# A change to a kernel

A Trainium2 kernel in raw Bass. Each change is traced through the code before it is run; then its result is given, and at the end why.

## The inputs

From the reference program:

~~~python
D_MODEL = 1024
BATCH = 1
SEQ = 256
DEPTH = 1
CHUNK = 64
Q_BLOCK = 128
N_MEM = 256
EPS = 1e-6
HG_HEADS = 4
HG_DK = 128
HG_DV = 128
HG_WIDTH = HG_HEADS * HG_DK
FOX_HEADS = 8
FOX_DH = 64
FOX_WIDTH = FOX_HEADS * FOX_DH
MEM_HEADS = 4
MEM_DH = 128
MEM_WIDTH = MEM_HEADS * MEM_DH
N_BRANCH = 3
D_FF = 2816
CONV_W = 3
IN_SPLITS = (HG_WIDTH, HG_WIDTH, HG_WIDTH, HG_WIDTH,
             FOX_WIDTH, FOX_WIDTH, FOX_WIDTH, FOX_HEADS,
             MEM_WIDTH, N_BRANCH * D_MODEL)
IN_COLS = 4 * HG_WIDTH + 3 * FOX_WIDTH + FOX_HEADS + MEM_WIDTH + N_BRANCH * D_MODEL
HEAD_DIM = 64
N_DIFF_HEADS = (D_MODEL // 2) // (2 * HEAD_DIM)
N_DIL_HEADS = (D_MODEL // 2) // HEAD_DIM
DIFF_WIDTH = N_DIFF_HEADS * 2 * HEAD_DIM
DIL_WIDTH = N_DIL_HEADS * HEAD_DIM
MIX_WIDTH = DIFF_WIDTH + DIL_WIDTH
D_FF_2 = 256 * ((8 * D_MODEL // 3 + 255) // 256)
DILATED_CONFIGS = ((128, 1), (512, 4), (2048, 16))
NUM_BUCKETS = 32
MAX_DISTANCE = 2048
_drawn_inputs = setup_inputs
def setup_inputs(seed=0):
    out = dict(first_inputs(seed))
    for name, value in second_inputs(seed + 1).items():
        if name != "x":
            out[name + "_2"] = value
    return out
def setup_inputs(seed=0):
    import zlib
    import numpy as np
    out = dict(_drawn_inputs(seed))
    spreads = {}
    factors = {'norm_mix_g': 3.459,
     'norm_mem_g': 8.0,
     'hgrn_lb_logits': 8.0,
     'hgrn_norm_g': 6.749,
     'fox_f_bias': 3.678,
     'fox_q_norm_g': 8.0,
     'fox_k_norm_g': 8.0,
     'mem_q_norm_g': 8.0,
     'mem_k_norm_g': 8.0,
     'norm_ffn_g': 11.135,
     'ffn_conv_b': 15.35,
     'ffn1_norm_2': 10.194,
     'lambda_q1_2': 200.0,
     'lambda_k2_2': 200.0,
     'ffn2_norm_2': 30.248,
     'mix_norm_2': 8.0,
     'lambda_k1_2': 64.0,
     'lambda_q2_2': 3.655,
     'subln_gain_2': 64.0,
     'rel_bias_2': 24.784}
    for name, (base, spread) in spreads.items():
        noise = np.random.default_rng([zlib.crc32(name.encode()), seed]).standard_normal(out[name].shape)
        drawn = base * np.exp(spread * noise) if base else spread * noise
        out[name] = __import__('jax').numpy.asarray(drawn.astype(out[name].dtype))
    for name, factor in factors.items():
        out[name] = (out[name] * factor).astype(out[name].dtype)
    return out
~~~

## The kernel

This version passes the check below. Parts that the changes do not touch are left out, as marked.

~~~python
import concourse.bass as bass
from concourse import mybir
from concourse.alu_op_type import AluOpType as ALU
from contextlib import ExitStack
F32 = mybir.dt.float32
F32R = mybir.dt.float32r
U8 = mybir.dt.uint8
I32 = mybir.dt.int32
ACT = mybir.ActivationFunctionType
AXX = mybir.AxisListType.X
EPS = 1e-6
ROOT = 1024 ** -0.5
# ... lines 13 to 17 left out
C_ID, C_TRI, C_CM = 0, 128, 256
# ... lines 19 to 39 left out
        before = self.free[b]
# ... lines 41 to 46 left out
        self.sem, self.n = sem, 0
# ... lines 48 to 71 left out
def weight_plan(I):
# ... lines 73 to 83 left out
    branches = [[(("br", bi, u), block(I[name], 0, 512, 512 * u, 512)) for u in range(2)]
                for bi, name in enumerate(("w_br_hgrn", "w_br_fox", "w_br_mem"))]
    plan += branches[0][:1]
    plan += [(("mk", u), cols(I["mem_kv_w"], 256 * u)) for u in range(2)]
    plan += row_halves("mv", I["mem_kv_w"], 512)
# ... lines 89 to 93 left out
        base = 0 if x == "a" else 1536
        for u in range(2):
            plan += [((n + x, u), cols(w_in2, base + a + 256 * u)) for n, a in (("q", 0), ("k", 512))]
        plan += row_halves("v" + x, w_in2, base + 1024)
    plan += wide_units(4, I["w_out_2"])
    plan += ffn_plan(2, I["ffn2_w_gate_2"], 0, I["ffn2_w_up_2"], 0, I["ffn2_w_down_2"])
    return plan
def v3(x):
    return x.rearrange("p (t n) -> p t n", t=2)
def heads(x, n):
    return x.rearrange("p (h d) -> p h d", h=n)
def build(nc, plan, I, out):
    ctx = ExitStack()
    with ctx:
        def sb(name, n, dt=F32, parts=128):
            return ctx.enter_context(nc.sbuf_tensor(name, [parts, n], dt))
        def sem(name):
            return ctx.enter_context(nc.semaphore(name))
        NR, NS = 3, 3
        raw = [sb(f"raw{i}", 2048) for i in range(NR)]
        C, VT, masks, F2 = sb("C", 512), sb("VT", 112), sb("masks", 6 * 32, U8), sb("F2", 256)
        Wh = sb("Wh", 64 + 2048 * NS, F32R)
        sm, RB = sb("sm", 704), sb("RB", 256)
        Wl = sb("Wl", 64 + 2048 * NS, F32R)
        wh, wl = ([w[:, 64 + 2048 * i:2112 + 2048 * i] for i in range(NS)] for w in (Wh, Wl))
        hT = sb("hT", 4096, F32R)
        hTh, hTl = hT[:, 0:2048], hT[:, 2048:4096]
        yTh, yTl = sb("yTh", 1024, F32R), sb("yTl", 1024, F32R)
        X, Hn = sb("X", 2048), sb("Hn", 2048)
        XT = sb("XT", 2048)
        diag, ones = sb("diag", 256), sb("ones", 144)[:, 0:128]
        FP = sb("FP", 112 + 6144)
        GT, BIGT = FP[:, 0:112], FP[:, 112:6256]
        HG = sb("HG", 5 * 1024)
        Am, Ax = sb("Am", 1024), sb("Ax", 512)
        Iv, Sg, Vt, Vm = sb("Iv", 1024), sb("Sg", 1024), sb("Vt", 1024), sb("Vm", 1024)
# ... lines 130 to 135 stand in the diff
        used = [0]
        def small(n):
            used[0] += n
            assert used[0] <= 704
            return sm[:, used[0] - n:used[0]]
        raw_in = [sem(f"raw_in{i}") for i in range(NR)]
        first_in = [sem(f"first_in{p}") for p in range(len(PIECES))]
        w1_in = [sem(f"w1_in{p}") for p in range(2)]
        x_in, c_in, vt_in, fb_in, lam_in, masks_in, mem_in, mt_in, gain_in, bias_in, out_st = (
            sem(n) for n in ("x_in", "c_in", "vt_in", "fb_in", "lam_in", "masks_in", "mem_in", "mt_in", "gain_in",
                             "bias_in", "out_st"))
        ff_hi, ff_lo, x0_hi = sem("ff_hi"), sem("ff_lo"), sem("x0_hi")
        xt_hi, xt_lo, mt_hi, mt_lo = (sem(n) for n in ("xt_hi", "xt_lo", "mt_hi", "mt_lo"))
        w0_hi, w0_lo, w1_hi, w1_lo = (sem(n) for n in ("w0_hi", "w0_lo", "w1_hi", "w1_lo"))
        ps_full = [sem(f"ps_full{b}") for b in range(8)]
        ps_free = [sem(f"ps_free{b}") for b in range(8)]
        w_hi, w_lo, turn_hi, down_done, half_done = (sem(n) for n in ("w_hi", "w_lo", "turn_hi", "down_done", "half_done"))
        turn_lo_half = sem("turn_lo_half")
        rstd_made, diag_made, ones_set = (sem(n) for n in ("rstd_made", "diag_made", "ones_set"))
        sq_made, ones_rounded = sem("sq_made"), sem("ones_rounded")
        rows_joined, rows_made = sem("rows_joined"), sem("rows_made")
        a_seq, v_seq, p_seq = sem("a_seq"), sem("v_seq"), sem("p_seq")
        f_sig, q_sig, q_made, g_sig, g_made = (sem(n) for n in ("f_sig", "q_sig", "q_made", "g_sig", "g_made"))
        am_clear, near_placed = sem("am_clear"), sem("near_placed")
        lb_sub, lb_exp, steps_set = sem("lb_sub"), sem("lb_exp"), sem("steps_set")
        lam_mul, lam_sum, lam_exp, lam_made = (sem(n) for n in ("lam_mul", "lam_sum", "lam_exp", "lam_made"))
        f_made, k_made, f_ln = (sem(n) for n in ("f_made", "k_made", "f_ln"))
        dec_sub, dec_exp, dec_mul = (sem(n) for n in ("dec_sub", "dec_exp", "dec_mul"))
        ch_sub, ch_exp, ch_mul = (sem(n) for n in ("ch_sub", "ch_exp", "ch_mul"))
        ho_sq, ho_sum, ho_rs, ya_made = (sem(n) for n in ("ho_sq", "ho_sum", "ho_rs", "ya_made"))
        lg_neg, lg_abs, lg_exp, lg_one, lg_ln, lf_made = (
            sem(n) for n in ("lg_neg", "lg_abs", "lg_exp", "lg_one", "lg_ln", "lf_made"))
        sums_kept, sums_in, fox_made = (sem(n) for n in ("sums_kept", "sums_in", "fox_made"))
# ... lines 169 to 174 stand in the diff
        mrg_fox, mrg_all, m_hi = (sem(n) for n in ("mrg_fox", "mrg_all", "m_hi"))
        cross_made, up_made, act_made = (sem(n) for n in ("cross_made", "up_made", "act_made"))
        cv_in, cv_out, ff_act, ff_y, y_hi, y_lo = (sem(n) for n in ("cv_in", "cv_out", "ff_act", "ff_y", "y_hi", "y_lo"))
        fin_sq, fin_hn, fin_rs, fin_a, fin_v = (sem(n) for n in ("fin_sq", "fin_hn", "fin_rs", "fin_a", "fin_v"))
        fin_pre, fin_root = sem("fin_pre"), sem("fin_root")
        ident = C[:, C_ID:C_ID + 128]
        tri = C[:, C_TRI:C_TRI + 128]
        cm = C[:, C_CM:C_CM + 256]
        def col(name, i=0):
            return VT[:, ROWS[name] + i:ROWS[name] + i + 1]
        Q, K, G, E0, E1 = (HG[:, 1024 * j:1024 * j + 1024] for j in range(5))
        E = (E0, E1)
        forget_own, forget_keys = Iv, (Vm[:, :], G)
        forget_sums = nc.dram_tensor("forget_sums", [8, 256], F32).ap()
        QA, KA = BIGT[:, 4096:5120], BIGT[:, 5120:6144]
        QB, KB = Q, K
        ROW = (slice(0, 64), slice(64, 128))
        first = BIGT[:, :].rearrange("p (k n) -> p k n", n=768)
        first_h, first_l = (w[:, 0:8 * STEP].rearrange("p (k n) -> p k n", n=STEP) for w in (Wh, Wl))
        gate_columns = GT[:, 48:112].rearrange("p (k n) -> p k n", n=8)
        merged, times = BIGT[:, 0:2048], K[:, 0:256]
        OA = Sg
        PT2 = PT + [Hn[:, 512 * j:512 * j + 512] for j in range(4)]
        lam4, lamp = Ax[:, 0:256], Ax[:, 256:384]
        final_gain = Q
        scratch_p, scratch_v = (small(16), small(16)), (small(16), small(16))
        stat = [(small(4), small(2)) for _ in range(5)]
        mstat = (small(4), small(2))
        fb = small(8)
        lbm, lbe, lb, omlb = small(4), small(8), small(4), small(4)
        lams, lam = small(2), small(1)
        c01, hoss, hoy = small(4), small(8), small(8)
        ffx, ffa = small(16), small(16)
        mn1, den1, rden = small(24), small(24), small(24)
        hss, hy, mss, my = small(32), small(32), small(16), small(16)
        mnA, denA, rA, rB = small(32), small(32), small(16), small(8)
# ... lines 211 to 221 left out
        U = {key: i for i, (key, _) in enumerate(plan)}
# ... lines 223 to 225 left out
        unit_end = {}
        turn_no, first_half = {}, {}
        half_count = [0]
        def full(key):
            return ps_full[at[key][0]], at[key][1]
        def free(key):
            return ps_free[at[key][0]], at[key][2]
        def emptied(key):
            return ps_free[at[key][0]], 1
        def gate_unit(u):
            return U[("gate", u // 2), u % 2]
        def raw_ready(i):
            return raw_in[i % NR], 16 * (i // NR)
        def width(i):
            return plan[i][1]
        def hT_at(k):
            return hTh[:, k * 256:k * 256 + 256], hTl[:, k * 256:k * 256 + 256]
        def x_first(k):
            return first[:, k, 0:256]
        def mem_turned(k):
            return XT[:, k * 256:k * 256 + 256]
        def w_first(k):
            return first[:, k, 256:768]
        def x_split(k):
            return (xt_hi, k) if k else (x0_hi, 1)
        def first_split(k, part, unit):
            return (unit, k // 4 + 1) if k % 4 == 3 else (part, k + 1 - k // 4)
        def first_done(k, part, unit):
            return (unit if k % 4 == 3 else part), 1
        def hT_both(k):
            return hT[:, :].rearrange("p (s n) -> p s n", s=2)[:, :, k * 256:k * 256 + 256]
        def sums(key):
            t = ps[:, 512 * at[key][0]:512 * at[key][0] + 1024].rearrange("p (m s n) -> p m s n", m=2, s=2)
            return t[:, :, 0, :], t[:, :, 1, :]
        def up_no(key):
            return 22 * key[1] + 2 * key[2] + key[3]
        def up_key(n):
            return "up", n // 22, n // 2 % 11, n % 2
        def crossed_out(n):
            return Am[:, n % 2 * 512:n % 2 * 512 + 512]
        def rows_no(key):
# ... lines 267 to 272 stand in the diff
            return yT_at(k) if k < 4 else hT_at(k - 4)
        def turned(a, i):
            return PT[i % 2] if a == 0 else PT[i // 2 % 2] if i < 8 else PT2[i % 6]
        def values_at(a, i):
            return i + 1 if a == 0 else 13 + i // 2 if i < 8 else 9 + i
        def combined(h):
            return Hn[:, 1024 + 512 * (h % 2):1536 + 512 * (h % 2)]
        def x_ready(k, p):
            if k in (1, 4):
                return free(("out", k, p // 2, 1))
            return free(("acc", k - 2, 3 if p > 1 else 1))
        def gain_col(g, k):
            return GT[:, 8 * g + k:8 * g + k + 1]
        def cuts(a, i):
            return ((0, 256), (256, 512)) if not a and i >= 8 else ((0, 128), (128, 384))
        def blocks(a, i):
            return [(0, 0), (1, 0), (0, 1), (1, 1)] if not a and i >= 8 else [(0, 0), (1, 0), (1, 1)]
        def shares_at(a, i):
            return i + 1 if a == 0 else i + 5
        def attended(a):
            return (mn1, den1, 0) if a == 0 else (mnA, denA, 12)
        def by_token(n):
            return RB[:, :].unsqueeze(1).to_broadcast([128, n, 256])
        def pe_program(pe):
            W, T = Banks(0, 1), Banks(2, 3, 4, 5)
            WF, UP = Banks(0, 1, 6, 7), Banks(0, 6)
            def take(key, b, filled=True):
                before = tiles.take(key, b, filled)
                if before:
                    pe.wait_ge(ps_free[b], before)
                return bank[b]
            def weights(i):
                pe.wait_ge(w_lo, i + 1)
            def three(o, lw, rw, ks, first, last, ready=None):
                (lh, ll), (rh, rl) = lw, rw
                for k in ks:
                    for j, (l, r) in enumerate(((lh, rh), (lh, rl), (ll, rh))):
# ... lines 310 to 331 left out
            def left(src, m):
                return (lambda k: src(k)[0][:, m * 128:m * 128 + 128], lambda k: src(k)[1][:, m * 128:m * 128 + 128])
            def right(src):
                return (lambda k: src(k)[0], lambda k: src(k)[1])
            def rows_out(key, banks, mid=None):
# ... lines 337 to 344 left out
                ins.then_inc(ps_full[b], 1)
                unit_end[i] = full(key)
            def crossed_rows(key, banks, mid=None):
                i = U[key]
                for m in range(2):
# ... lines 350 to 356 left out
                    narrow(t, weight_left(i, 256, m * 128)[1], EIGHT, True).then_inc(ps_full[b], 1)
                    if m == 0 and mid:
                        mid()
                unit_end[i] = full(key + (1,))
# ... lines 361 to 363 left out
            def up_each(*keys):
                for key in keys:
# ... lines 366 to 372 left out
                    ins.then_inc(ps_full[b], 1)
                    unit_end[U[key]] = full(key)
            def up_both(*keys):
# ... lines 376 to 383 left out
                for j in range(2):
# ... lines 385 to 387 left out
                    ins.then_inc(ps_full[bs[j]], 1)
                    unit_end[U[keys[j]]] = full(keys[j])
            def toks_out(key, banks, src=hT_at, ready=None, mid=None):
# ... lines 391 to 393 left out
                for m in range(2):
                    ins = three(t[:, m * 256:m * 256 + 256], left(src, m), weight_right(i, 256), EIGHT, True, True,
# ... lines 396 to 398 left out
                ins.then_inc(ps_full[b], 1)
                unit_end[i] = full(key)
            def toks_halves(name, banks, mids):
                bs = [banks.take(), banks.take()]
                for r in range(2):
                    i = U[name, r]
                    weights(i)
                    for m in range(2):
                        t = bank[bs[m]] if r else take((name, m), bs[m])
                        ins = three(t[:, :], left(hT_at, m), weight_wide(i, r), EIGHT[4 * r:4 * r + 4], r == 0, r == 1)
                        if r:
                            ins.then_inc(ps_full[bs[m]], 1)
                        elif m == 1:
                            ins.then_inc(half_done, 1)
                            half_count[0] += 1
                            unit_end[i] = (half_done, half_count[0])
                        if (r, m) in mids:
                            mids[r, m]()
                unit_end[i] = full((name, 1))
            def turn(key, src, p, n, split=True):
# ... lines 419 to 422 left out
                for q in range(4):
                    k, m = 2 * p + q // 2, q % 2
                    ins = pe.transpose(t[:, q * 128:q * 128 + 128], src[:, m * n + k * 128:m * n + k * 128 + 128], ident)
                ins.then_inc(ps_full[b], 1)
# ... lines 427 to 432 left out
            def spread(k):
# ... lines 434 to 439 left out
                pe.matmul(t[:, 0:256], onesr[:, :], DL[:, :], start=False, stop=True).then_inc(ps_full[b], 1)
            def norm_pair(key0, key1, k):
# ... lines 442 to 444 left out
                def part(j, ks, first, last):
                    for m in range(2):
# ... lines 447 to 450 left out
                        if last:
                            ins.then_inc(ps_full[bs[j][m]], 1)
                for half, ks in enumerate((EIGHT[4:], EIGHT[:4])):
                    for j in range(2):
# ... lines 455 to 466 left out
                        if half:
                            unit_end[U[keys[j]]] = full(keys[j] + (1,))
            def up_pair(keys, k):
# ... lines 470 to 479 left out
                def lows(j, ks, last):
# ... lines 481 to 483 left out
                    if last:
                        ins.then_inc(ps_full[bs[j]], 1)
                        unit_end[U[keys[j]]] = full(keys[j])
# ... lines 487 to 506 left out
            def first_products(k, x, w, begin, end):
                for m in range(2):
                    for c, (a, z) in enumerate(edge):
                        ins = pe.matmul(ts[m][c][:, 0:z - a], x[:, m * 128:m * 128 + 128], w[:, k, a:z], start=begin, stop=end)
                        if end:
                            ins.then_inc(ps_full[bs[c][m]], 1)
# ... lines 513 to 525 left out
            unit_end[U["hg", 0]] = unit_end[U["hg", 1]] = full(("hg", 1, 1))
            i, b = U["hf", 0], T.take()
            t = take(("hf", 0), b)
            for m in range(2):
                for n, ks in enumerate((EIGHT[0:4], EIGHT[4:8])):
# ... lines 531 to 533 left out
            ins.then_inc(ps_full[b], 1)
            unit_end[i] = full(("hf", 0))
# ... lines 536 to 540 left out
            def own_products():
# ... lines 542 to 549 left out
                ins.then_inc(ps_full[b], 1)
            def level_products(n):
# ... lines 552 to 559 left out
                ins.then_inc(ps_full[b], 1)
            def cross_products():
# ... lines 562 to 567 left out
                ins.then_inc(ps_full[b], 1)
            def hgrn_out():
                for m in range(2):
# ... lines 571 to 583 left out
                    ins.then_inc(ps_full[6 + m], 1)
# ... lines 585 to 599 left out
            pe.matmul(t[:, 0:128], diag[:, 0:128], tri, start=True, stop=True)
            pe.matmul(t[:, 128:256], diag[:, 0:128], ones[:, :], start=True, stop=False)
            pe.matmul(t[:, 128:256], diag[:, 128:256], tri, start=False, stop=True).then_inc(ps_full[b], 1)
            def mem_scores(i):
                b, u, c = T.take(), (i - 8) // 2, (i - 8) * 256
                t = take(("s", 0, i), b)
                if i % 2 == 0:
                    pe.wait_ge(*free(("ht", "mq", u)))
                    pe.wait_ge(*free(("ht", "mk", u)))
                for m in range(2):
                    x, z = cuts(0, i)[m]
                    ins = pe.matmul(t[:, x:z], G[:, c + m * 128:c + m * 128 + 128], Am[:, c:c + z - x], start=True, stop=True)
                ins.then_inc(ps_full[b], 1)
            def pair_scores(a, i):
                bs = [T.take(), T.take()]
                ts = [take(("s", a, i + j), bs[j]) for j in range(2)]
                if a == 0:
                    if i % 4 == 0:
                        pe.wait_ge(*free(("ht", "fq", i // 4)))
                        pe.wait_ge(*free(("ht", "fk", i // 4)))
                elif i % 4 == 0:
                    pe.wait_ge(rows_made, i // 2 + 2)
                (q, k), c = ((QA, KA) if a and i < 8 else (Q, K)), i % 8 // 2 * 256
                for m in range(2):
                    x, z = cuts(a, i)[m]
                    for j in range(2):
                        ins = pe.matmul(ts[j][:, x:z], q[ROW[j], c + m * 128:c + m * 128 + 128], k[ROW[j], c:c + z - x],
                                        start=True, stop=True)
                        if m == 1:
                            ins.then_inc(ps_full[bs[j]], 1)
            def turns(a, i):
                b = T.take()
                t = take(("t", a, i), b)
                if a and i < 8:
                    pe.wait_ge(comb_made, i + 1)
                    src = combined(i // 2)
# ... lines 636 to 641 stand in the diff
                ins.then_inc(ps_full[b], 1)
            def values(a, i):
                h = MAPS2[i][1]
                ob = bank[OBANK["diff", h]]
                take(("do", h), OBANK["diff", h], False)
                if h == 0:
                    for m in range(2):
                        pe.wait_ge(*free(("va", m)))
                pe.wait_ge(*free(("t", a, i)))
                for m in range(2):
                    js = [(j, kb) for j, (m2, kb) in enumerate(blocks(a, i)) if m2 == m]
                    for x, (j, kb) in enumerate(js):
                        ins = pe.matmul(ob[:, m * 128:m * 128 + 128], turned(a, i)[:, j * 128:j * 128 + 128],
                                        Vt[:, kb * 512 + h * 128:kb * 512 + h * 128 + 128],
                                        start=x == 0, stop=x == len(js) - 1)
                ins.then_inc(pv_done, 1)
            def pair_values(a, i):
                h = i if a == 0 else i - 8
                v, key = (Vt, ("fo", h // 4)) if a == 0 else (Vm, ("bo", h // 4))
                if h % 4 == 0:
                    take(key, 6 + h // 4, False)
                    turn_no[key] = len(turn_no) + 1
                    for m in range(2):
                        pe.wait_ge(*free(("fv" if a == 0 else "vb", m)))
                o = bank[6 + h // 4][:, h // 2 % 2 * 256:h // 2 % 2 * 256 + 256]
                for j in range(2):
                    pe.wait_ge(*free(("t", a, i + j)))
                for kb, c in enumerate((slice(0, 256), slice(256, 384))):
                    for j in range(2):
                        x = kb * 512 + (h + j) * 64
                        ins = pe.matmul(o[64 * j:64 * j + 64, 128 * kb:256], v[:, x:x + 64], turned(a, i + j)[:, c],
                                        start=kb == 0, stop=kb == 1)
                        if kb == 1:
                            ins.then_inc(pv_done, 1)
            def mem_values(i):
                h = i - 8
                if h % 2 == 0:
                    take(("mo", h // 2), 6 + h // 2, False)
                    turn_no["mo", h // 2] = len(turn_no) + 1
                    pe.wait_ge(*free(("mv", 1)))
                pe.wait_ge(*free(("t", 0, i)))
                for kb in range(2):
                    ins = pe.matmul(bank[6 + h // 2][:, h % 2 * 256:h % 2 * 256 + 256],
                                    Vm[:, kb * 512 + h * 128:kb * 512 + h * 128 + 128],
                                    turned(0, i)[:, kb * 256:kb * 256 + 256], start=kb == 0, stop=kb == 1)
# ... lines 687 to 699 left out
            def head_turn(name, u, src):
                pe.wait_ge(h_made, HEADS.index((name, u)) + 1)
                turn(("ht", name, u), src, u, 512, False)
            def branch(bi, u, m, src, ready=None):
                i, b = U["br", bi, u], W.take()
                t = take(("br", bi, u, m), b)
                if m == 0:
                    weights(i)
                three(t[:, :], left(src, m), weight_wide(i, 0), EIGHT[:4], True, True, ready).then_inc(ps_full[b], 1)
                unit_end[i] = full(("br", bi, u, m))
            def merged_turn(p):
                t = take(("mg", p), 6 + p % 2)
                pe.wait_ge(mrg_all, p // 2 * 2 + 2)
                for q in range(4):
                    x = p // 2 * 1024 + q % 2 * 512 + (p % 2 * 2 + q // 2) * 128
                    ins = pe.transpose(t[:, q * 128:q * 128 + 128], merged[:, x:x + 128], ident)
                ins.then_inc(ps_full[6 + p % 2], 1)
# ... lines 717 to 742 left out
            toks_halves("mv", W, {(0, 1): lambda: head_turn("mk", 0, E1), (1, 0): lambda: (mem_scores(8), mem_scores(9))})
# ... lines 744 to 767 left out
            def stretch(key, t, m, ks):
                ins = three(t[:, :], left(yhT_at, m), weight_wide(U[key], key[3]), ks, ks[0] == 0, ks[-1] == 7)
                if ks[-1] == 7:
                    ins.then_inc(ps_full[at["out", key[1], key[2], m][0]], 1)
                if m == 1 and ks[-1] == 7:
                    unit_end[U[key]] = full(("out", key[1], key[2], 1))
                elif m == 1 and ks[-1] == 3:
                    ins.then_inc(half_done, 1)
                    half_count[0] += 1
                    unit_end[U[key]] = (half_done, half_count[0])
# ... lines 778 to 796 left out
            for n, ks in enumerate(((4, 5), (6, 7))):
# ... lines 798 to 814 left out
            def ffn(f, k, k_next):
                for j in range(11):
# ... lines 817 to 823 left out
                    if 1 <= j < (9 if k_next is None else 10):
# ... lines 825 to 828 left out
                        unit_end[U["down", f, j - 1]] = (down_done, 10 * f + j)
# ... lines 830 to 836 left out
                unit_end[U["down", f, 9]] = (down_done, 10 * f + 10)
                down_begin(f, 10)
                for n in (2, 3, 0, 1):
                    down_part(f, 10, n).then_inc(ps_full[acc[n]], 1)
# ... lines 841 to 844 left out
                unit_end[U["down", f, 10]] = full(("acc", f, 1))
            def last_units(f):
# ... lines 847 to 850 left out
                unit_end[U["down", f, 8]] = (down_done, 10 * f + 9)
# ... lines 852 to 855 left out
                down_part(f, 10, 2).then_inc(ps_full[acc[2]], 1)
                down_part(f, 10, 0).then_inc(ps_full[acc[0]], 1)
                down_part(f, 9, 3)
                down_part(f, 10, 3).then_inc(ps_full[acc[3]], 1)
                down_part(f, 9, 1).then_inc(ps_full[acc[1]], 1)
                unit_end[U["down", f, 9]] = full(("acc", f, 1))
                b0 = UP.take()
                for h in range(2):
                    b = b0 + h
                    t = take(("last", h), b)
                    down_part(f, 10, 1, t, 256 * h, 256).then_inc(ps_full[b], 1)
# ... lines 867 to 877 left out
            crossed_rows(("kb", 0), W, mid=lambda: step(1, None, None, [5]))
            step(1, None, 7)
            crossed_rows(("qb", 1), W, mid=lambda: step(1, 8, None, [7]))
            crossed_rows(("kb", 1), W, mid=lambda: (turns(1, 8), step(1, 10)))
# ... lines 882 to 901 left out
            for n, ks in enumerate(((4, 5), (6, 7))):
# ... lines 903 to 907 left out
        def act_program(act):
            seq = Count(a_seq)
            hi_next = [0]
            def hi_to(i):
                while hi_next[0] <= min(i, NU - 1):
# ... lines 913 to 915 left out
                    if j >= NS:
                        act.wait_ge(*unit_end[j - NS])
                    act.wait_ge(*raw_ready(j))
                    act.activation(wh[j % NS][:, 0:n], raw[j % NR][:, 0:n], ACT.Copy).then_inc(w_hi, 1)
# ... lines 920 to 959 left out
            def gained_hi(ks, g, src, made):
                for k in ks:
                    act.activation(hTh[:, k * 256:k * 256 + 256], src(k), ACT.Copy, scale=gain_col(g, k)).then_inc(made, 1)
            def norm_turns(k, hold):
# ... lines 964 to 966 left out
                act.wait_ge(*unit_end[hold])
# ... lines 968 to 972 left out
            for n, ks in enumerate(PIECES):
# ... lines 974 to 998 left out
            for m in range(2):
                for c in range(2):
                    act.wait_ge(*free(("hg", m, c)))
                act.activation(P[m][:, :], Sg[:, m * 512:m * 512 + 512], ACT.Sigmoid).then_inc(g_sig, 1)
# ... lines 1003 to 1044 left out
            for u in range(12):
# ... lines 1046 to 1070 left out
                elif u == 10:
                    for m in range(2):
                        act.wait_ge(*full(("ho", m)))
                        act.activation(P[m][:, :], bank[6 + m][:, :], ACT.Square).then_inc(ho_sq, 1)
# ... lines 1075 to 1084 left out
            def head_norm(name, u, src, dst, sq):
                toks_scaled(v3(dst)[:, :, u * 256:u * 256 + 256], (name, u), src)
# ... lines 1087 to 1105 left out
            def exps(a, i):
# ... lines 1107 to 1114 left out
                for m in range(2):
                    x, z = cuts(a, i)[m]
                    c = slice(2 * i + m, 2 * i + m + 1)
                    act.activation(P[i % 2][:, x:z], t[:, x:z], ACT.Exp, bias=mn[:, c], scale=-1.0,
# ... lines 1119 to 1130 left out
            for u, keys in enumerate(forget_keys):
# ... lines 1132 to 1151 left out
            act.wait_ge(*unit_end[U["mq", 1]])
# ... lines 1153 to 1163 left out
            begin(("br", 0, 0))
# ... lines 1165 to 1170 left out
            begin(("mv", 0))
            begin(("mv", 1))
            half_scaled(Vm, "mv", 0, mrs)
            exps(0, 8)
            exps(0, 9)
            half_scaled(Vm, "mv", 1, mrs)
            begin(("br", 0, 1))
            act.wait_ge(*unit_end[U["mv", 1]])
# ... lines 1179 to 1182 left out
            begin(("br", 1, 0))
            begin(("br", 1, 1))
            for p in range(2):
                values_hi(("mo", p), values_at(0, 9 + 2 * p), hTh[:, 1024:2048], p)
            def merged_hi(p):
                h = (hTh if p > 1 else yTh)[:, p % 2 * 512:p % 2 * 512 + 512]
                act.wait_ge(*full(("mg", p)))
                act.wait_ge(*unit_end[U["br", 1, 1] if p > 1 else U["br", 0, 1]])
                act.activation(h, bank[6 + p % 2][:, :], ACT.Copy).then_inc(m_hi, 1)
            begin(("br", 2, 0))
            begin(("br", 2, 1))
# ... lines 1194 to 1198 left out
            def project(k):
# ... lines 1200 to 1204 left out
                act.wait_ge(*unit_end[U["wo", k, 1, 0] - 1])
# ... lines 1206 to 1223 left out
            def ffn(f, k, yT_free, k_next):
                for j in range(11):
                    n = 11 * f + j
                    keys = (("up", f, j, 0), ("up", f, j, 1))
                    c, g = P[j % 2], PT[j % 2]
# ... lines 1229 to 1266 left out
                    if j >= 2:
                        act.wait_ge(*unit_end[U["down", f, j - 2]])
                    elif j == 0:
                        act.wait_ge(*unit_end[yT_free])
                    act.activation(yTh[:, j % 2 * 512:j % 2 * 512 + 512], g[:, :], ACT.Copy).then_inc(y_hi, 1)
                if k_next is not None:
# ... lines 1273 to 1275 left out
                    act.wait_ge(*unit_end[U["down", f, 9] - 1])
# ... lines 1277 to 1311 left out
            begin(("kb", 0))
            keep_rows(("kb", 0), 0)
            keep_rows(("kb", 0), 1)
# ... lines 1315 to 1321 left out
            begin(("kb", 1))
            keep_rows(("kb", 1), 0)
            exps(1, 10)
            exps(1, 11)
            keep_rows(("kb", 1), 1)
# ... lines 1327 to 1331 left out
            act.wait_ge(*unit_end[U["down", 1, 10]])
# ... lines 1333 to 1339 left out
            act.wait_ge(*unit_end[U["vb", 1]])
# ... lines 1341 to 1375 left out
        def dve_program(dve):
            seq = Count(v_seq)
            lo_next = [0]
            def lo_to(i):
                while lo_next[0] <= min(i, NU - 1):
# ... lines 1381 to 1384 left out
                    dve.tensor_tensor(wl[j % NS][:, 0:n], raw[j % NR][:, 0:n], wh[j % NS][:, 0:n].bitcast(F32),
                                      ALU.subtract).then_inc(w_lo, 1)
            def lo_half(j, part):
# ... lines 1388 to 1392 left out
                dve.tensor_tensor(wl[j % NS][:, c], raw[j % NR][:, c], wh[j % NS][:, c].bitcast(F32),
# ... lines 1394 to 1405 left out
            def turn_lo_gained(key, p, g):
                dve.wait_ge(turn_hi, turn_no[key])
                for j in range(2):
                    c = slice(p * 512 + j * 256, p * 512 + j * 256 + 256)
                    dve.scalar_tensor_tensor(out=hTl[:, c], in0=bank[at[key][0]][:, j * 256:j * 256 + 256],
# ... lines 1411 to 1426 left out
            def norm_end(k):
# ... lines 1428 to 1432 left out
                for m, c in enumerate(halves):
                    dve.tensor_scalar(DH[:, c], ident, y[:, m:m + 1], None, ALU.mult).then_inc(*seq.next())
                dve.wait_ge(*seq.now())
                for m, c in enumerate(halves):
                    dve.scalar_tensor_tensor(out=DL[:, c], in0=ident, scalar=y[:, m:m + 1], in1=DH[:, c].bitcast(F32),
# ... lines 1438 to 1463 left out
                    dve.tensor_tensor(d[:, m, :], t[:, m, :], v3(crossed_out(n))[:, m, :],
                                      ALU.add).then_inc(*emptied((key, key + ("x",))[m]))
            def rows_scaled(dst, key, scale=None):
                o, i = v3(dst), v3(bank[at[key][0]][:, :])
                dve.wait_ge(*full(key))
                if scale is None:
                    ins = dve.tensor_tensor(o, i, by_token(2), ALU.mult)
                else:
                    ins = dve.scalar_tensor_tensor(out=o, in0=i, scalar=scale, in1=by_token(2), op0=ALU.mult, op1=ALU.mult)
                ins.then_inc(*emptied(key))
            def gained_lo(ks, g, src, hi_made, made):
                for k in ks:
                    c = slice(k * 256, k * 256 + 256)
                    dve.wait_ge(hi_made, k + 1)
                    dve.scalar_tensor_tensor(out=hTl[:, c], in0=src(k), scalar=gain_col(g, k), in1=hTh[:, c].bitcast(F32),
                                             op0=ALU.mult, op1=ALU.subtract).then_inc(made, 1)
            dve.wait_ge(first_in[0], 16)
            dve.tensor_scalar(hTh[:, 0:256], x_first(0), gain_col(0, 0), None, ALU.mult).then_inc(x0_hi, 1)
            dve.tensor_copy(first_h[:, :, 512:STEP], gate_columns).then_inc(ff_hi, 1)
            for k in EIGHT:
                c = slice(k * 256, k * 256 + 256)
                dve.wait_ge(*x_split(k))
                dve.scalar_tensor_tensor(out=hTl[:, c], in0=x_first(k), scalar=gain_col(0, k), in1=hTh[:, c].bitcast(F32),
                                         op0=ALU.mult, op1=ALU.subtract).then_inc(xt_lo, 1)
                dve.wait_ge(*first_split(k, w0_hi, w_hi))
                dve.tensor_tensor(first_l[:, k, 0:512], w_first(k), first_h[:, k, 0:512].bitcast(F32),
                                  ALU.subtract).then_inc(*first_done(k, w0_lo, w_lo))
                if k == 0:
                    dve.wait_ge(ff_hi, 1)
                    dve.tensor_tensor(first_l[:, :, 512:STEP], gate_columns, first_h[:, :, 512:STEP].bitcast(F32),
                                      ALU.subtract).then_inc(ff_lo, 1)
            for p in range(2):
                c = slice(p * 1024, p * 1024 + 1024)
                dve.wait_ge(*((w_hi, 3) if p else (w1_hi, 1)))
                dve.tensor_tensor(wl[2][:, c], raw[2][:, c], wh[2][:, c].bitcast(F32),
                                  ALU.subtract).then_inc(*((w_lo, 1) if p else (w1_lo, 1)))
# ... lines 1500 to 1505 stand in the diff
            for u in range(2):
                rows_scaled(E0[:, u * 512:u * 512 + 512], ("hf", u))
            lo_to(U["hi", 0])
            for m in range(2):
                s = Sg[:, m * 512:m * 512 + 512]
                dve.wait_ge(g_sig, m + 1)
                dve.tensor_tensor(s, s, P[m][:, :], ALU.mult).then_inc(g_made, 1)
            for u in range(2):
                begin(("hq", u))
                s = Q[:, u * 512:u * 512 + 512]
                rows_scaled(s, ("hq", u))
                dve.wait_ge(q_sig, u + 1)
                dve.tensor_tensor(s, s, E1[:, u * 512:u * 512 + 512], ALU.mult).then_inc(q_made, 1)
            L0, L1 = VT[:, ROWS["lb"]:ROWS["lb"] + 4], VT[:, ROWS["lb"] + 4:ROWS["lb"] + 8]
            dve.wait_ge(vt_in, 16)
            dve.tensor_tensor(lbm, L0, L1, ALU.max).then_inc(*seq.next())
            dve.wait_ge(*seq.now())
            dve.tensor_tensor(lbe[:, 0:4], L0, lbm, ALU.subtract).then_inc(lb_sub, 1)
            dve.tensor_tensor(lbe[:, 4:8], L1, lbm, ALU.subtract).then_inc(lb_sub, 1)
            dve.wait_ge(lb_exp, 1)
            dve.tensor_tensor(lbm, lbe[:, 0:4], lbe[:, 4:8], ALU.add).then_inc(*seq.next())
            dve.wait_ge(*seq.now())
            dve.reciprocal(lbm, lbm).then_inc(*seq.next())
            dve.wait_ge(*seq.now())
            dve.tensor_tensor(lb, lbe[:, 0:4], lbm, ALU.mult).then_inc(*seq.next())
            dve.wait_ge(*seq.now())
            dve.tensor_scalar(omlb, lb, -1.0, 1.0, ALU.mult, ALU.add).then_inc(*seq.next())
            dve.wait_ge(lam_mul, 2)
            dve.tensor_reduce(lams, lamp.rearrange("p (a b) -> p a b", a=2), AXX, ALU.add).then_inc(lam_sum, 1)
            dve.wait_ge(*seq.now())
            for h in range(4):
                z = E0[:, h * 256:h * 256 + 256]
                if h % 2 == 0:
                    dve.wait_ge(f_sig, h // 2 + 1)
                dve.tensor_scalar(z, z, omlb[:, h:h + 1], lb[:, h:h + 1], ALU.mult, ALU.add).then_inc(*seq.next())
            begin(("hi", 0))
# ... lines 1542 to 1608 left out
            def hgrn_sums():
                for m in range(2):
                    dve.wait_ge(ho_sq, m + 1)
                    dve.tensor_reduce(hoss[:, 4 * m:4 * m + 4], heads(P[m][:, :], 4), AXX, ALU.add).then_inc(ho_sum, 1)
            def hgrn_scaled():
                dve.wait_ge(ho_rs, 1)
                dve.wait_ge(g_made, 2)
                for m in range(2):
                    s = Sg[:, m * 512:m * 512 + 512]
                    dve.tensor_tensor(heads(P[m][:, :], 4), heads(bank[6 + m][:, :], 4),
# ... lines 1619 to 1621 left out
                    dve.tensor_tensor(s, s, P[m][:, :], ALU.mult).then_inc(ya_made, 1)
# ... lines 1623 to 1654 left out
            def shares(a, i):
# ... lines 1656 to 1659 left out
                for m in range(2):
                    x, z = cuts(a, i)[m]
                    dve.tensor_scalar(P[i % 2][:, x:z], P[i % 2][:, x:z], r[:, c + m:c + m + 1], None,
                                      ALU.mult).then_inc(*((share_made, 1) if m else seq.next()))
            def combine(h):
# ... lines 1665 to 1671 left out
                for m in range(2):
                    x, z = cuts(1, i)[m]
                    dve.scalar_tensor_tensor(out=combined(h)[:, x:z], in0=P[1][:, x:z], scalar=c[:, m:m + 1], in1=P[0][:, x:z],
# ... lines 1675 to 1682 left out
            def guards(a, i):
# ... lines 1684 to 1686 left out
                for m in range(2):
                    x, z = cuts(a, i)[m]
# ... lines 1689 to 1696 left out
            def copies(a, i):
                key = ("t", a, i)
                n = 128 * len(blocks(a, i))
# ... lines 1700 to 1706 left out
            def gated(bi, u, half):
                p = 2 * u + half
                key = ("br", bi, u, half)
# ... lines 1710 to 1767 left out
            begin(("br", 0, 0))
# ... lines 1769 to 1777 left out
            begin(("mv", 0))
            begin(("mv", 1))
# ... lines 1780 to 1785 left out
            for p in range(2):
                turn_lo_part(("fo", p), hTh, hTl, p)
            begin(("br", 0, 1))
# ... lines 1789 to 1796 left out
            begin(("br", 1, 0))
# ... lines 1798 to 1801 left out
            begin(("br", 1, 1))
            for p in range(2):
                turn_lo_part(("mo", p), hTh[:, 1024:2048], hTl[:, 1024:2048], p)
            gated(1, 1, 1)
            def merged_lo(p):
                h, l = (x[:, p % 2 * 512:p % 2 * 512 + 512] for x in ((hTh, hTl) if p > 1 else (yTh, yTl)))
                dve.wait_ge(m_hi, p + 1)
                dve.tensor_tensor(l, bank[6 + p % 2][:, :], h.bitcast(F32), ALU.subtract).then_inc(*emptied(("mg", p)))
            begin(("br", 2, 0))
            gated(2, 0, 0)
            gated(2, 0, 1)
            begin(("br", 2, 1))
# ... lines 1814 to 1840 left out
            def ffn(f, k, scale, k_next):
                for j in range(11):
                    n = 11 * f + j
                    ka, kv = ("up", f, j, 0), ("up", f, j, 1)
                    c, g = P[j % 2], PT[j % 2]
# ... lines 1846 to 1952 left out
            begin(("kb", 0))
            diff_out(2)
            join_rows(K[:, 0:512], ("kb", 0))
# ... lines 1956 to 1970 left out
            begin(("kb", 1))
            join_rows(K[:, 512:1024], ("kb", 1))
# ... lines 1973 to 1993 left out
            for p in range(2):
                turn_lo_part(("bo", p), hTh, hTl, p)
# ... lines 1996 to 2045 left out
        def pool_program(pool):
# ... lines 2047 to 2103 left out
            def head_scaled(name, u, src, y, n):
                v = v3(src)[:, :, u * 256:u * 256 + 256].rearrange("p t (h d) -> p t h d", d=n)
# ... lines 2106 to 2121 left out
                head_scaled("fk", u, E1, hy, 64)
            head_rstd(mss[:, 0:8], my[:, 0:8], 128, ("mq", 1))
            for u in range(2):
                head_scaled("mq", u, E0, my, 128)
            for u in range(2):
                head_rstd(mss[:, 8 + 4 * u:12 + 4 * u], my[:, 8 + 4 * u:12 + 4 * u], 128, ("mk", u))
                head_scaled("mk", u, E1, my, 128)
            for p in range(4):
                d = merged[:, p * 512:p * 512 + 512]
                pool.wait_ge(*free(("br", 1, p // 2, p % 2)))
                pool.tensor_tensor(d, d, BIGT[:, 2048 + p * 512:2048 + p * 512 + 512], ALU.add).then_inc(mrg_fox, 1)
            pool.wait_ge(oa_sum, 1)
            rstd(oass, oay, 128)
            pool.wait_ge(*seq.now())
            va = OA[:, :].rearrange("p (a d) -> p a d", d=128)
            pool.tensor_tensor(va, va, oay.unsqueeze(2).to_broadcast([128, 8, 128]), ALU.mult).then_inc(oa_done, 1)
        def sp_program(sp):
            def load(i):
                if i >= NR + 2:
                    sp.wait_ge(w_lo, i - NR + 1)
                sp.dma_start(raw[i % NR][:, 0:width(i)], I["units"][i, :, 0:width(i)]).then_inc(raw_in[i % NR], 16)
            for n, ks in enumerate(PIECES):
                c = slice(112 + ks[0] * 768 if n else 0, 880 + ks[-1] * 768)
                sp.dma_start(FP[:, c], I["first"][:, c]).then_inc(first_in[n], 16)
            for p in range(2):
                c = slice(p * 1024, p * 1024 + 1024)
                sp.dma_start(raw[2][:, c], I["units"][2, :, c]).then_inc(w1_in[p], 16)
            load(3)
            load(4)
            sp.dma_start(v3(X[:, :]), I["x"][0].rearrange("(t p) n -> p t n", p=128)).then_inc(x_in, 16)
            sp.dma_start(C[:, :], I["const"]).then_inc(c_in, 16)
            sp.dma_start(VT[:, 0:NROWS], I["columns"]).then_inc(vt_in, 16)
            sp.dma_start(lam4, I["lambdas"]).then_inc(lam_in, 16)
            sp.dma_start(fb, I["forget_bias"]).then_inc(fb_in, 16)
            sp.dma_start(masks[:, :], I["masks"]).then_inc(masks_in, 16)
            for i in range(5, NU):
# ... lines 2158 to 2163 stand in the diff
                sp.dma_start(out[0, 0:128, nh * 512:nh * 512 + 512],
                             Hn[:, nh * 512:nh * 512 + 512]).then_inc(out_st, 16)
            sp.wait_ge(fin_v, 1)
            sp.dma_start(out[0, 128:256, 0:512], Hn[:, 1024:1536]).then_inc(out_st, 16)
            sp.wait_ge(out_st, 64)
        blk = ctx.enter_context(nc.Block())
        blk.tensor(pe_program)
        blk.scalar(act_program)
        blk.vector(dve_program)
        blk.gpsimd(pool_program)
        blk.sync(sp_program)
def constants():
    import numpy as np
    p = np.arange(128)
    c = np.zeros((128, 512), np.float32)
    c[:, C_ID:C_ID + 128] = np.eye(128)
    c[:, C_TRI:C_TRI + 128] = p[:, None] <= p[None, :]
    c[:, C_CM + 128:C_CM + 256] = np.where(p[None, :] <= p[:, None], 0.0, BIG)
    m = np.zeros((128, 6, 32), np.float32)
    s, t = p[:, None] % 32, p[None, :32]
    m[:, 0, :] = s == t
    for n, b in enumerate(HALVES[:5]):
        m[:, n + 1, :] = (s // (2 * b) == t // (2 * b)) & (s // b % 2 == 0) & (t // b % 2 == 1)
    d = 128 + p[:, None] - np.arange(256)[None, :]
    far = np.minimum(31, 16 + (np.log(np.maximum(d, 1) / 16) / np.log(128.0) * 16).astype(np.int64))
    row = np.where(d < 0, -1, np.where(d < 16, d, far))
    times = (d <= 128) * 1 + (d % 4 == 0) + (d % 16 == 0)
    log_times = np.where((d < 0) | (times == 0), 0.0, np.log(np.maximum(times, 1)))
    return c, m.reshape(128, 192).astype(np.uint8), row, times, log_times.astype(np.float32)
def laid_out(inputs):
    import numpy as np
    I = {name: np.asarray(a) for name, a in inputs.items()}
    c, masks, row, times, log_times = constants()
    weights = weight_plan(I)
    plan = [(key, w.shape[0] // 128 * w.shape[1]) for key, w in weights]
    units = np.zeros((len(plan), 128, 2048), np.float32)
    for i, (_, w) in enumerate(weights):
# ... lines 2201 to 2240 left out
~~~

## The check

Each version is built for the chip and then run in the instruction-level simulator with its race detector on. The run must end, and the outputs must be finite and agree with the reference within bounds. A version can fail by a data race, a semaphore race, a deadlock, NaN or inf, wrong values, a read of memory that it has not written, or a refusal by the build. The simulator fills memory that was never written with NaN and refuses most reads of bytes that still belong to an earlier tile.

## Change 1, to the kernel above

~~~diff
--- before.py
+++ after.py
@@ -130,6 +130,7 @@
         P = [sb(f"P{i}", 512) for i in range(2)]
         PT = [sb(f"PT{i}", 512) for i in range(2)]
         Near = PT[0][:, 0:256]
+        identr = sb("identr", 128, F32R)
         onesr, DH, DL = sb("onesr", 128, F32R), sb("DH", 256, F32R), sb("DL", 256, F32R)
         ps = ctx.enter_context(nc.psum_tensor("ps", [128, 4096], F32))
         bank = [ps[:, 512 * i:512 * i + 512] for i in range(8)]
@@ -169,6 +170,7 @@
         lf_clear = sem("lf_clear")
         mem_sq, mem_rs, gate_sig = (sem(n) for n in ("mem_sq", "mem_rs", "gate_sig"))
         h_sq, h_sum, h_made = (sem(n) for n in ("h_sq", "h_sum", "h_made"))
+        ident_made, shares_in = sem("ident_made"), sem("shares_in")
         guard, pv_done, comb_made, share_made = sem("guard"), sem("pv_done"), sem("comb_made"), sem("share_made")
         bias_neg, bias_made = sem("bias_neg"), sem("bias_made")
         oa_sq, oa_sum, oa_done, sub_made = (sem(n) for n in ("oa_sq", "oa_sum", "oa_done", "sub_made"))
@@ -267,6 +269,8 @@
             return "ab".index(key[0][1]) * 4 + key[1] * 2 + "qk".index(key[0][0])
         def kept(key):
             return (Am, E1)[rows_no(key) % 2]
+        def shares_turned(i):
+            return hTl[:, 1024 + i % 2 * 512:1536 + i % 2 * 512]
         def yT_at(k):
             return yTh[:, k * 256:k * 256 + 256], yTl[:, k * 256:k * 256 + 256]
         def yhT_at(k):
@@ -636,6 +640,15 @@
                 else:
                     pe.wait_ge(share_made, shares_at(a, i))
                     src = P[i % 2]
+                if not a and i in (8, 9):
+                    pe.wait_ge(ident_made, 1)
+                    pe.wait_ge(shares_in, 16 * (i - 7))
+                    src = shares_turned(i)
+                    for j, (m, kb) in enumerate(blocks(a, i)):
+                        o = cuts(a, i)[m][0] + kb * 128
+                        ins = pe.transpose(t[:, j * 128:j * 128 + 128].bitcast(F32R), src[:, o:o + 128], identr[:, :])
+                    ins.then_inc(ps_full[b], 1)
+                    return
                 for j, (m, kb) in enumerate(blocks(a, i)):
                     o = cuts(a, i)[m][0] + kb * 128
                     ins = pe.transpose(t[:, j * 128:j * 128 + 128], src[:, o:o + 128], ident)
@@ -1500,6 +1513,7 @@
             lo_next[0] = 3
             lo_to(U["hq", 0])
             dve.wait_ge(c_in, 16)
+            dve.tensor_copy(identr[:, :], ident).then_inc(ident_made, 1)
             norm_end(0)
             lo_to(U["hq", 1])
             spread_out(0)
@@ -2158,6 +2172,11 @@
                 if i == gate_unit(0):
                     sp.dma_start(v3(Hn[:, :]), I["mem"][0].rearrange("(t p) n -> p t n", p=128)).then_inc(mem_in, 16)
                     sp.dma_start(XT[:, :], I["mem_turned"]).then_inc(mt_in, 16)
+                if i == U["br", 1, 1] + NR:
+                    sp.wait_ge(*unit_end[U["mv", 1]])
+                    for p in (8, 9):
+                        sp.wait_ge(share_made, shares_at(0, p))
+                        sp.dma_start(shares_turned(p).bitcast(F32), P[p % 2][:, :]).then_inc(shares_in, 16)
                 load(i)
             for n, nh in enumerate((1, 0)):
                 sp.wait_ge(fin_a, n + 1)
~~~

### Trace

1. The hunks in order.
 - SBUF: `identr`, [128,128] F32R.
 - Semaphores `ident_made` and `shares_in`.
 - Helper `shares_turned(i)`: i=8 gives hTl columns 1024:1536, i=9 gives 1536:2048.
 - PE `turns`: for a=0, i in (8, 9), waits on `ident_made` 1 and `shares_in` 16 or 32, then four F32R transposes from hTl into PSUM.
 - DVE: a copy of `ident` into `identr` after `c_in`.
 - SP: before load(U["br",1,1]+3), waits for `mv` 1, then for p=8, 9 a wait on `share_made` and a DMA from P[p%2] to hTl, both incrementing `shares_in` by 16.

2. Space, in fp32 words per partition. raw 6144, C 512, VT 112, masks 48 and F2 256 give 7072. Wh 6208, sm 704, RB 256 and Wl 6208 bring 20448. hT 4096, yTh/yTl 2048, X and Hn 4096, and XT 2048 bring 32736. diag and ones 400, FP 6256, HG 5120, Am and Ax 1536, and Iv/Sg/Vt/Vm 4096 bring 50144. P and PT 2048 and onesr/DH/DL 640 bring 52832, which is 211,328 bytes. `identr` adds 512: 211,840. The Trainium skill's usable figure is about 208 KiB. It fits by about 1,000.

3. `identr`. The DVE writes all 128 columns after `dve.wait_ge(c_in, 16)` and increments `ident_made` once; the PE waits for 1. No other name covers these bytes. The 0/1 values survive any rounding. Closed.

4. Operand legality. The DMA runs F32 to F32 because of `.bitcast(F32)`, so it is no cast on an SP queue. Source and destination are 128 x 512 in SBUF. The transposes take F32R data and F32R identity with output viewed as F32R, so the dtypes match. Does the transpose round? Transposes write the input dtype uncast, so exactness is expected. Whether the builder objects to F32R bytes placed by an F32 DMA, the Trainium skill does not say; this remains a small doubt.

5. Who owns hTl 1024:2048? Before: `toks_halves("mv", ...)` reads hT_at(k) for all k, and `unit_end[i] = full((name, 1))` marks its end; SP waits on `unit_end[U["mv", 1]]`, and matmuls complete in order. The program for PE is traced first, so the entry exists. After: `turn_lo_part(("mo", p), ..., hTl[:, 1024:2048], p)` writes these columns. Its high part uses `values_at(0, 9)` = 10 for p=0, a `pv_done` count reached only after mem_values(9), which stands on the PE queue behind both turns. The `fo` pair writes only hTl 0:1024. No overlap is found.

6. Who owns P[0] and P[1]? SP waits `share_made` ≥ shares_at(0,8) = 9, then ≥ 10; `shares` increments on m=1, after the m=0 piece on the FIFO DVE, so cuts 0:256 and 256:512 are both made. The next writer, exps(0,10), needs P[0] released; its waits (1107 to 1114) are left out. If they go by the bank of ("t",0,8), the PE has already waited for the DMA, so the order carries through.

7. Can SP be stuck ahead of its new block? load(br11+2) stands before it and waits `w_lo` ≥ br11, so unit br10 must be converted. With the apparent order mv0, mv1, br01, br10, br11, br10 is mv1+2 and its slot was mv0's, freed by `half_done`. The body of `begin` is left out. `lo_to(U["hi", 0])` printed before `begin(("hq", 0))` suits a lookahead of two, which would convert br10 at begin(mv,1), before shares 8. Behind the block, the withheld load is mv1+6, which no share needs. No cycle follows from the printed lines.

8. The semaphore `shares_in`. Values by hand: SP passes `share_made` ≥ 9, issues DMA 8, passes `share_made` ≥ 10, issues DMA 9. Nothing on SP waits for DMA 8 to finish before DMA 9. PE waits 16 for i=8 and 32 for i=9. Can the 16 be met other than by DMA 8? The Trainium skill's DMA page says a transfer posts its 16 as one increment from each of up to 16 engines that finish independently, and that two DMAs in flight on one semaphore let an intermediate wait pass early. With 128 partitions each DMA uses 16 engines. If 15 parts of DMA 8 and one of DMA 9 have arrived, the value is 16 while one engine's partitions of hTl 1024:1536 are still old. The transpose for i=8 would then read them.

9. Does something hold DMA 9 back until PE passes its first wait? That would require share 9 to depend on turns(0,8). The ACT issues `exps(0, 8)` and `exps(0, 9)` back to back into different buffers, P[0] and P[1]; the PE issues mem_scores(8) and mem_scores(9) together in one mid. Share 9 needs only score 9 and its own sum. The only possible barrier is DVE order: copies(0,8), which waits for ("t",0,8), standing before shares(0,9). Lines 1780 to 1785 and 1789 to 1796 that decide it are left out. The paired shape of the printed calls on PE and ACT speaks for both shares before the copies.

10. Comparison with the kernel's other DMA waits, as a matter of counts: `raw_in` is one per slot, with reuse gated by `w_lo`; `first_in` and `w1_in` have one semaphore per piece; `out_st` is waited only at its full 64. None of these printed waits takes an intermediate value with two transfers in flight. `shares_in` at 16 does. The wait at 32 is a full total and is sound.

11. Weighing. Space, ownership of hTl, the identity and the SP position close on printed lines or nearly so. The remaining fault is the wait for 16 that two concurrent DMAs can jointly meet. It needs no odd values, only that the two transfers lack an order, and a race detector judges that rather than the timing. The stale read behind it would be a data race as a consequence, but the semaphore is the first thing wrong. A hidden DVE order, or a builder objection on F32R, are the alternatives. The forecast is a semaphore race on `shares_in`.

Verdict before the run: it fails with a semaphore race (chance of passing: 21 in 100).

### Result

The version failed with a semaphore race.

~~~text
SemaphoreRace: PE (I-1614) waits for semaphore $209 shares_in >= 16, which can be met by SP (I-9646) (incremented it to 16) and also by SP (I-9648) (incremented it to 32): on hardware the wait may pass after either.
~~~

## Trying a fix

Step 8 found it: $209 `shares_in` >= 16 on PE I-1614 is the wait for i=8, and SP I-9646 and I-9648 are DMAs 8 and 9. Each DMA needs its own semaphore, as `raw_in` has per slot; PE then waits for a full 16.

~~~diff
--- before.py
+++ after.py
@@ -171,5 +171,5 @@
         mem_sq, mem_rs, gate_sig = (sem(n) for n in ("mem_sq", "mem_rs", "gate_sig"))
         h_sq, h_sum, h_made = (sem(n) for n in ("h_sq", "h_sum", "h_made"))
-        ident_made, shares_in = sem("ident_made"), sem("shares_in")
+        ident_made, shares_in = sem("ident_made"), [sem(f"shares_in{i}") for i in range(2)]
         guard, pv_done, comb_made, share_made = sem("guard"), sem("pv_done"), sem("comb_made"), sem("share_made")
         bias_neg, bias_made = sem("bias_neg"), sem("bias_made")
@@ -643,5 +643,5 @@
                 if not a and i in (8, 9):
                     pe.wait_ge(ident_made, 1)
-                    pe.wait_ge(shares_in, 16 * (i - 7))
+                    pe.wait_ge(shares_in[i - 8], 16)
                     src = shares_turned(i)
                     for j, (m, kb) in enumerate(blocks(a, i)):
@@ -2177,5 +2177,5 @@
                     for p in (8, 9):
                         sp.wait_ge(share_made, shares_at(0, p))
-                        sp.dma_start(shares_turned(p).bitcast(F32), P[p % 2][:, :]).then_inc(shares_in, 16)
+                        sp.dma_start(shares_turned(p).bitcast(F32), P[p % 2][:, :]).then_inc(shares_in[p - 8], 16)
                 load(i)
             for n, nh in enumerate((1, 0)):
~~~

Each semaphore now receives one increment of 16 from one DMA, so neither wait can be met by the other transfer. One more semaphore is used; counted upward from $209 over the printed names, the total likely stays below 256. SBUF does not change. The remaining risks are the left-out waits that guard `P` against `exps(0, 10)`, and any rounding in the F32R transposes. A pass is more likely than not. Chance of passing: 77 in 100.

The patched version passed the check.

The run confirms that one semaphore per copy cures the fault, and that the program of that version passes in the simulator; the patched version was not run on a chip. The patch gives up no overlap and no part of the change: nothing makes copy 9 wait for copy 8, and the cost is one semaphore. The try rests on the left-out waits in `exps`, which guard `P`; the pass bears them out in the simulator without showing them.

## Why change 1 failed

For a wait for at least a count, an increment that the wait did not count is safe when it is ordered after the wait, or after the increments that the wait counted. The second copy's increment is ordered after neither. Before the change `turns` read `P[i % 2]` directly behind its wait on `share_made`, and no DMA lay between. By the page that step 8 cites, a chip could transpose old bytes of `hTl` in place of shares; change 1 was not run on a chip.

The trace in hindsight. The verdict's forecast was right. Step 8 decided it, and step 2's space total recounts to about 1,000 bytes under the usable figure.

Steps 6, 7 and 9 rested on left-out lines: the waits in `exps`, the body of `begin`, and the DVE order of copies and shares. Step 6's "the PE has already waited for the DMA" does not hold for change 1, where the wait for 16 can pass before copy 8 has finished; it holds with the patch. Step 9 leaned on the paired calls; the message confirms that no order holds the second increment behind the wait. The pass of the patched version, which keeps the F32R transposes, the F32 copies and the SP position, settles in the simulator the doubts of steps 4, 6 and 7.

To carry over. When a change lets two producers, such as two DMAs, increment one semaphore and a consumer waits for the first one's total, check that something holds the second increment back until that wait has passed or the first has completed; otherwise give each its own semaphore or wait for the total of both.
